# A change to a kernel

A Trainium2 kernel in Tile. Each change is traced through the code before it is run; then its result is given, and at the end why.

## The inputs

From the reference program:

~~~python
D_MODEL = 2048
BATCH = 1
SEQ = 256
DEPTH = 2
GRID_W = 64
CTX_LEN = 256
N_BRANCH = 4
BRANCH_W = 512
HEAD_DIM = 64
NA_HEADS = BRANCH_W // HEAD_DIM
NA_WIN_ROWS = 8
NA_WIN_COLS = 16
POOL_SIZES = (2, 4, 8, 16)
POOL_GROUP = BRANCH_W // len(POOL_SIZES)
GQA_Q_HEADS = BRANCH_W // HEAD_DIM
GQA_KV_HEADS = 2
Q_BLOCK = 128
ROPE_THETA = 10000.0
CONV_WIDTH = 31
EPS = 1e-6
PROJ_PARTS = (
    ("a_k", BRANCH_W), ("a_v", BRANCH_W),
    ("c_k", GQA_KV_HEADS * HEAD_DIM), ("c_v", GQA_KV_HEADS * HEAD_DIM),
    ("a_q", BRANCH_W), ("c_q", BRANCH_W),
    ("a_gate", BRANCH_W), ("b_in", BRANCH_W), ("b_gate", BRANCH_W),
    ("c_gate", BRANCH_W), ("d_glu", 2 * BRANCH_W), ("d_gate", BRANCH_W),
    ("merge", N_BRANCH * D_MODEL),
)
KV_COLS = 2 * BRANCH_W + 2 * GQA_KV_HEADS * HEAD_DIM
IN_COLS = sum(w for _, w in PROJ_PARTS)
kernel_name = "hybrid_parallel_gated_diffusion_block"
_drawn_inputs = setup_inputs
def setup_inputs(seed: int = 0) -> dict:
    key = jax.random.key(seed)
    ks = jax.random.split(key, 24)
    f = jnp.float32
    nrm = lambda k, shape, s: jax.random.normal(k, shape, f) * s
    return {
        "x": nrm(ks[0], (BATCH, SEQ, D_MODEL), 1.0),
        "c": nrm(ks[1], (BATCH, D_MODEL), 1.0),
        "ctx": nrm(ks[2], (BATCH, CTX_LEN, D_MODEL), 1.0),
        "c_ctx": nrm(ks[3], (D_MODEL,), 1.0),
        "w_ada": nrm(ks[4], (DEPTH, D_MODEL, 3 * D_MODEL), D_MODEL ** -0.5),
        "b_ada": nrm(ks[5], (DEPTH, 3 * D_MODEL), 0.01),
        "g_pre": 1.0 + nrm(ks[6], (DEPTH, D_MODEL), 0.05),
        "g_post": 1.0 + nrm(ks[7], (DEPTH, D_MODEL), 0.05),
        "w_in": nrm(ks[8], (DEPTH, D_MODEL, IN_COLS), D_MODEL ** -0.5),
        "na_rpb": nrm(ks[9], (DEPTH, NA_HEADS, 2 * NA_WIN_ROWS - 1, 2 * NA_WIN_COLS - 1), 0.1),
        "pool_w": nrm(ks[10], (DEPTH, len(POOL_SIZES), POOL_GROUP, POOL_GROUP), POOL_GROUP ** -0.5),
        "pool_scale": 1.0 + nrm(ks[11], (DEPTH, BRANCH_W), 0.1),
        "q_norm": 1.0 + nrm(ks[12], (DEPTH, HEAD_DIM), 0.05),
        "k_norm": 1.0 + nrm(ks[13], (DEPTH, HEAD_DIM), 0.05),
        "conv_w": nrm(ks[14], (DEPTH, CONV_WIDTH, BRANCH_W), CONV_WIDTH ** -0.5),
        "conv_b": nrm(ks[15], (DEPTH, BRANCH_W), 0.01),
        "conv_ln_g": 1.0 + nrm(ks[16], (DEPTH, BRANCH_W), 0.05),
        "conv_ln_b": nrm(ks[17], (DEPTH, BRANCH_W), 0.01),
        "conv_pw": nrm(ks[18], (DEPTH, BRANCH_W, BRANCH_W), BRANCH_W ** -0.5),
        "w_branch": nrm(ks[19], (DEPTH, N_BRANCH, BRANCH_W, D_MODEL), BRANCH_W ** -0.5),
        "w_out": nrm(ks[20], (DEPTH, D_MODEL, D_MODEL), D_MODEL ** -0.5),
    }
def setup_inputs(seed=0):
    import zlib
    import numpy as np
    out = dict(_drawn_inputs(seed))
    spreads = {}
    factors = {'b_ada': 3.121,
     'na_rpb': 8.0,
     'q_norm': 8.0,
     'k_norm': 8.0,
     'conv_b': 8.0,
     'conv_ln_g': 2.957,
     'conv_ln_b': 8.0}
    for name, (base, spread) in spreads.items():
        noise = np.random.default_rng([zlib.crc32(name.encode()), seed]).standard_normal(out[name].shape)
        drawn = base * np.exp(spread * noise) if base else spread * noise
        out[name] = __import__('jax').numpy.asarray(drawn.astype(out[name].dtype))
    for name, factor in factors.items():
        out[name] = (out[name] * factor).astype(out[name].dtype)
    return out
~~~

## The kernel

This version passes the check below. Parts that the changes do not touch are left out, as marked.

~~~python
from contextlib import ExitStack
from collections import deque
import numpy as np
import concourse.bass as bass
import concourse.tile as tile
from concourse import mybir
from concourse._compat import with_exitstack
F32 = mybir.dt.float32
F32R = mybir.dt.float32r
AF = mybir.ActivationFunctionType
ALU = mybir.AluOpType
AX = mybir.AxisListType
D = 2048
NK = 16
# ... lines 15 to 41 left out
CST = {}
# ... lines 43 to 48 left out
class Step:
    __slots__ = ("unit", "half", "mm", "post", "pre", "pulls", "again", "cap")
    def __init__(self, unit, half, mm, post=None, pre=None, pulls=("", ""), again=False, cap=1.9):
        self.unit, self.half, self.mm, self.post, self.pre = unit, half, mm, post, pre
        self.pulls, self.again, self.cap = pulls, again, cap
class Unit:
    def __init__(self, src, widths, raw="raw", split="w", keep=False):
        self.src, self.widths, self.keep = src, widths, keep
        self.rpool, self.spool = raw, split
        self.raw = None
        self.hi = {}
        self.lo = {}
class Kernel:
# ... lines 62 to 68 stand in the diff
        self.tc, self.nc, self.a, self.out = tc, tc.nc, a, out
        nc = tc.nc
        self.V, self.S, self.T, self.G = nc.vector, nc.scalar, nc.tensor, nc.gpsimd
        pool = lambda n, b, **k: ctx.enter_context(tc.tile_pool(name=n, bufs=b, **k))
        self.cp = pool("const", 1)
        self.rp = pool("raw", self.NRAW)
        self.hp = pool("whi", self.NHI)
        self.lp = pool("wlo", self.NLO)
# ... lines 77 to 81 left out
        self.units = []
# ... lines 83 to 89 left out
    def u(self, p="u", dt=F32):
        return self.up.tile([128, 512], dt, name=self.nm(p), tag="u")
    def us(self, n, T, p="u", dt=F32):
        if T == 512:
            return [self.u(p, dt)[:, :] for _ in range(n)]
        r = []
        while len(r) < n:
# ... lines 97 to 101 left out
    def sm(self, n):
        return self.sp.tile([128, 64], F32, name=self.nm("sm"), tag="sm")[:, 0:n]
    def const(self, name, w, dt=F32):
        return self.cp.tile([128, w], dt, name=name)
    def defer(self, fn):
        self.dq.append(fn)
    def flush(self):
        q, self.dq = self.dq, []
        for fn in q:
            fn()
# ... lines 112 to 118 left out
    def split(self, hi, lo, src, lag=False):
        self.S.copy(hi, src)
        sub = lambda: self.V.tensor_tensor(lo, src, hi.bitcast(F32), ALU.subtract)
        self.defer(sub) if lag else sub()
    def mm3(self, out, wh, wl, xh, xl, first, last):
        mm = self.T.matmul
        mm(out, wh, xh, start=first, stop=False)
        mm(out, wh, xl, start=False, stop=False)
        mm(out, wl, xh, start=False, stop=last)
    def cst(self, l, name, i=0, n=1):
        o, _ = CST[name]
        return self.cs[:, l * NCST + o + i:l * NCST + o + i + n]
    def rstd(self, src, n, inv):
        V = self.V
        v, s, r, t = (self.sm(n) for _ in range(4))
        V.tensor_scalar(v, src, inv, EPS, ALU.mult, ALU.add)
# ... lines 135 to 141 left out
    def tok_sums(self, acc, T, out):
        accs = acc if isinstance(acc, list) else [acc]
        for j in range(T // 128):
            for i, a in enumerate(accs):
                self.T.matmul(out[:, 2 * j:2 * j + 2], a[:, j * 128:(j + 1) * 128], self.ones[:, 0:2],
                              start=i == 0, stop=i == len(accs) - 1)
    def tok_bcast(self, r, T, out, step=2):
        for j in range(T // 128):
            self.T.matmul(out[:, j * 128:(j + 1) * 128], r[:, step * j:step * j + 1].to_broadcast([128, 128]),
                          self.ident, is_transpose=True)
    def add(self, unit, half, mm, **k):
        if unit not in self.units[-2:]:
            self.units.append(unit)
        self.prog.append(Step(unit, half, mm, **k))
    def later(self, d, fn):
        self.later_q.append([self.j + d, fn])
    def pull(self, q):
        i = 0
        while i < len(q):
# ... lines 161 to 166 left out
            if not light:
                break
        return i > 0
    def need(self, fn, what):
        n = 0
        if not fn():
            self.flush()
        while not fn():
            assert self.pull(self.side) or self.pull(self.back), what
            self.flush()
            n += 1
        if n:
            self.log.append((self.j, what, n))
# ... lines 180 to 197 stand in the diff
            if i >= len(prog) or i > self.j + (self.LOOK if self.j > self.SLOW else 1) or prog[i].unit.raw is None:
                return False
            if prog[i].again or prog[i].unit.spool == "u":
                return True
            return len({(id(p.unit), p.half) for p in prog[self.j:i + 1] if p.unit.spool == "w"}) <= n
        def piece(i, pool, n, dt_op):
            x, h = prog[i].unit, prog[i].half
            w, o = x.widths[h], sum(x.widths[:h])
            if x.spool == "w":
                t = [pool.tile([128, 1024], F32R, name=self.nm(n), tag=n)[:, 0:w]]
            else:
                t = [self.u(n, F32R)[:, 0:512] for _ in range(w // 512)]
            w //= len(t)
            for k, d in enumerate(t):
                dt_op(d, x.raw[:, o + k * w:o + (k + 1) * w], k)
            return t
        def hi_op(i):
# ... lines 215 to 233 stand in the diff
                while nh <= nl or (nh == nl + 1 and ahead(nh, self.NHI)):
                    hi_op(nh)
                    nh += 1
                lo_op(nl)
                nl += 1
            for fn in post:
                fn()
            post = []
            due = [f for f in self.later_q if f[0] <= self.j]
            self.later_q = [f for f in self.later_q if f[0] > self.j]
            for _, fn in due:
                fn()
            if st.pre:
                st.pre()
            hi, lo = st.unit.hi[st.half], st.unit.lo[st.half]
            if st.again or not st.unit.keep:
                del st.unit.hi[st.half], st.unit.lo[st.half]
            if st.unit.spool == "w":
                hi, lo = hi[0], lo[0]
            self.cap = st.cap
            for part in range(2):
                if part:
                    self.flush()
# ... lines 257 to 262 stand in the diff
        for fn in post:
            fn()
        self.flush()
        return self.log
    def setup(self):
        nc, a, V, S = self.nc, self.a, self.V, self.S
        self.cs = self.const("cs", 2 * NCST)
        self.ct = self.const("ct", 32)
        self.ident = self.const("ident", 128)
        self.onesr = self.const("onesr", 128, F32R)
        self.ones = self.const("ones", 128)
        self.perm = self.const("perm", 128)
        self.hsum = self.const("hsum", 50, F32R)
        self.row1 = self.const("row1", 32, F32R)
        self.sx = self.const("sx", 8)
        self.zs = self.const("zs", 8)
# ... lines 279 to 285 stand in the diff
        for k in range(NK):
            t = self.u("x")
            nc.sync.dma_start(t, a["xT"][k])
            self.x.append(t)
        for i, n in enumerate(("ident", "cst", "perm")):
            nc.sync.dma_start(self.cs if n == "cst" else getattr(self, n), a[n])
# ... lines 292 to 305 stand in the diff
            S.activation(t, self.x[k], AF.Square)
            if k:
                V.tensor_tensor(sq, sq, t, ALU.add)
            else:
                sq = t
        st = {}
        def sums():
            p = st["p"] = self.ps()
            self.tok_sums(sq, 512, p)
        def rstd():
            V.tensor_copy(self.sx, st["p"][:, 0:8])
            st["r"] = self.rstd(self.sx, 8, 1.0 / D)
        def bcast():
            p = st["p"] = self.ps()
            self.tok_bcast(st["r"], 512, p)
        def copy():
# ... lines 322 to 335 stand in the diff
            V.tensor_scalar(self.hlf[:, l * 132 + 124:l * 132 + 132], self.cst(l, "ln_g", 0, 8), 0.5, None, ALU.mult)
    def mod_cols(self, l, k, scale, shift):
        ab = self.ab[l].rearrange("p (k c s) -> p k c s", c=2, s=2)
        self.V.tensor_scalar(ab[:, k, 0, :], scale, self.cst(l, "b_scale", k), self.cst(l, "g_pre", k),
                             ALU.add, ALU.mult)
        self.V.tensor_scalar(ab[:, k, 1, :], shift, self.cst(l, "b_shift", k), None, ALU.add)
    def modulate(self, l, k, s, out, xn):
        ab = self.ab[l].rearrange("p (k c s) -> p k c s", c=2, s=2)
        self.S.activation(out, xn, AF.Identity, scale=ab[:, k, 0, s:s + 1], bias=ab[:, k, 1, s:s + 1])
    def startup(self):
        V, S, T = self.V, self.S, self.T
        self.hh, self.hl = [None] * NK, [None] * NK
        def build(k):
            xn = self.x[k]
            for s in range(2):
                self.modulate(0, k, s, xn[:, s * 256:(s + 1) * 256], xn[:, s * 256:(s + 1) * 256])
            hi, lo = self.u("hh", F32R), self.u("hl", F32R)
            self.split(hi, lo, xn, lag=True)
# ... lines 354 to 386 stand in the diff
                    self.later(2 + i, lambda i=i: build(2 * g + i))
            return post
        pk = {}
        def kout(k, h):
            def mm(hi, lo, part):
                for c in (((0, 1), (2, 3)), ((4, 5), (6,)))[h][part]:
                    if k == 0:
                        pk[c] = self.ps("pk")
                    s = slice((c - 4 * h) * 128, (c - 4 * h + 1) * 128)
                    self.mm3(pk[c], hi[:, s], lo[:, s], self.hh[k][0], self.hl[k][0], k == 0, k == 15)
            return mm
        def kpost():
            for c, (n, i) in enumerate(KO[0]):
# ... lines 400 to 409 stand in the diff
                    x = Unit(self.a[f"wk0{h}"][k], [512 - 128 * h], raw="u")
                    self.add(x, 0, kout(k, h), post=kpost if k == 15 and h else None)
                    yield
        ks = add_k()
# ... lines 414 to 420 stand in the diff
    def store(self, l, n, i, p):
        V, S = self.V, self.S
        L = self.L
        T = L["T"] if n not in ("a_k", "a_v", "c_k", "c_v") else 512
        p = p[:, 0:T]
        if n.endswith("_gate"):
            b = n[0]
            t = self.slot(b + "g", i, T)
# ... lines 429 to 443 left out
        else:
            t = self.slot(n, i, T)
            S.copy(t, p)
            L[n, i] = t
    def slot(self, key, i, T, dt=F32):
# ... lines 449 to 455 left out
    def try_gate(self, b, i):
        L = self.L
        if (b, i) in L["gate"] and (b, i) in L["outr"] and (b, i) not in L["done"]:
            t = L["gate"].pop((b, i))
# ... lines 460 to 465 left out
    def proj_mm(self, box, xh, xl, T, half, nk=8):
        def mm(hi, lo, part):
            if half == 0 and part == 0:
                box.append(self.ps("pm"))
            XH, XL = xh(), xl()
            for i in range(part * nk // 2, (part + 1) * nk // 2):
                k = half * nk + i
                s = slice(i * 128, (i + 1) * 128)
                o = 0
                n = len(XH[k])
                for e, (ph, pl) in enumerate(zip(XH[k], XL[k])):
                    w = ph.shape[-1]
                    wh, wl = (hi[:, s], lo[:, s]) if not isinstance(hi, list) else (
                        t[i // 4][:, i % 4 * 128:i % 4 * 128 + 128] for t in (hi, lo))
                    self.mm3(box[0][:, o:o + w], wh, wl, ph, pl, k == 0 and e == 0,
                             k == 2 * nk - 1 and e == n - 1)
                    o += w
        return mm
    def pool_task(self, l):
        L, V, S, T = self.L, self.V, self.S, self.T
# ... lines 486 to 489 left out
        inv = [self.u("inv") for _ in range(2)]
# ... lines 491 to 494 left out
        self.split(ph, pl, pw, lag=True)
# ... lines 496 to 500 left out
        def finish(g, acc):
            d = {}
            def parts():
                d["h"], d["l"] = self.us(1, W, "dh", F32R)[0], self.us(1, W, "dl", F32R)[0]
                self.split(d["h"], d["l"], acc, lag=True)
            def mm():
                d["p"] = self.ps()[:, 0:W]
                s = slice(g * 128, (g + 1) * 128)
                self.mm3(d["p"], ph[:, s], pl[:, s], d["h"], d["l"], True, True)
            def evac():
                o = self.slot("ob", g, W)
                S.activation(o, d.pop("p"), AF.Copy, scale=self.cst(l, "pool_scale", g))
                self.defer(lambda: self.out_ready("b", g, o))
            return deque([lambda: None, parts, lambda: None, lambda: None, mm, evac])
        self.spent = 0
        for g, ksz in enumerate(POOLS):
            src = L.pop(("b_in", g))
            acc = self.us(1, W, "pacc")[0]
            a3 = acc.rearrange("p (s t) -> p s t", s=ns)
            u3 = src.rearrange("p (s t) -> p s t", s=ns)
            V.tensor_copy(acc, src)
            for d in range(-(ksz // 2), ksz - ksz // 2):
                if d == 0:
                    continue
                lo, hi = max(0, -d), min(256, 256 - d)
                V.tensor_tensor(a3[:, :, lo:hi], a3[:, :, lo:hi], u3[:, :, lo + d:hi + d], ALU.add)
# ... lines 527 to 535 left out
            V.tensor_tensor(acc, acc, src, ALU.subtract)
# ... lines 537 to 539 left out
        while any(fins):
            tick()
            yield
    def conv_task(self, l):
        L, V, S, T = self.L, self.V, self.S, self.T
# ... lines 545 to 550 left out
        while self.busy:
            self.pull(self.back)
            yield
        for i in range(4):
            src = L.pop(("du", i))
            acc = self.slot("cacc", i, W)
            a3 = acc.rearrange("p (s t) -> p s t", s=ns)
            u3 = src.rearrange("p (s t) -> p s t", s=ns)
            c = i * TAPS + TAPS // 2
            V.tensor_scalar(acc, src, hlf[:, c:c + 1], self.cst(l, "conv_b", i), ALU.mult, ALU.add)
            for j in range(TAPS):
# ... lines 562 to 564 left out
                lo, hi = max(0, -d), min(256, 256 - d)
                c = i * TAPS + j
                V.scalar_tensor_tensor(a3[:, :, lo:hi], u3[:, :, lo + d:hi + d], hlf[:, c:c + 1], a3[:, :, lo:hi],
# ... lines 568 to 578 left out
        self.split(th, tl, t, lag=True)
# ... lines 580 to 582 left out
        T.matmul(p, self.onesr, th, start=True, stop=False)
        T.matmul(p, self.onesr, tl, start=False, stop=True)
# ... lines 585 to 599 left out
        r = self.rstd(p[:, 0:W // 64], W // 64, 1.0 / 512)
# ... lines 601 to 607 left out
        for i in range(7):
# ... lines 609 to 615 left out
            if 0 <= i - 3 < 4:
                self.split(sh[i - 3], sl[i - 3], accs[i - 3], lag=True)
# ... lines 618 to 625 left out
    def conv_pw(self, l):
        x = Unit(self.a["convpw"][l], [1024, 1024])
        def mm(half):
            def f(hi, lo, part):
                L = self.L
                W = L["T"]
                c = 2 * half + part
                if c == 0:
                    self.need(lambda: "conv" in L, "conv")
                sh, sl = L["conv"]
                p = L["cp", c] = self.ps()[:, 0:W]
                for k in range(4):
                    s = slice((part * 4 + k) * 128, (part * 4 + k + 1) * 128)
                    self.mm3(p, hi[:, s], lo[:, s], sh[k], sl[k], k == 0, k == 3)
            return f
        def post(half):
            def f():
                L = self.L
                for c in (2 * half, 2 * half + 1):
                    o = self.slot("od", c, L["T"])
                    self.S.activation(o, L.pop(("cp", c)), AF.Copy, scale=0.5)
# ... lines 647 to 650 left out
        for half in range(2):
            self.add(x, half, mm(half), post=post(half))
    def attn(self, units):
        n = len(units)
        at = lambda i: units[i] if 0 <= i < n else None
        units[0]["prep"][0]()
        yield
        units[0]["prep"][1]()
# ... lines 659 to 687 left out
    def att_s(self, x):
        q, kd, kl = (x["pair"][n][x["row"] // 64] for n in ("q", "kd", "kl"))
        if x["lat"]:
            ss = [self.ps("s")[:, :] for _ in range(2)]
# ... lines 692 to 700 left out
    def stack(self, src, w):
        r = self.us(2, w, "qs", F32R)
        for h, t in enumerate(r):
            a, b = slice(64 * h, 64 * h + 64), slice(64 - 64 * h, 128 - 64 * h)
            self.S.copy(t[a], src[a])
            self.defer(lambda t=t, a=a, b=b: self.V.tensor_tensor(t[b], src[a], t[a].bitcast(F32), ALU.subtract))
        return r
    def double(self, src):
        kd, kl = [self.u("kd", F32R) for _ in range(2)], [self.u("kl", F32R) for _ in range(2)]
        for h in range(2):
            a, b = slice(64 * h, 64 * h + 64), slice(64 - 64 * h, 128 - 64 * h)
            for o in (a, b):
                self.S.copy(kd[h][o], src[a])
            def low(t=kd[h], a=a, b=b, d=kl[h]):
                for o in (a, b):
                    self.V.tensor_tensor(d[o], src[a], t[a].bitcast(F32), ALU.subtract)
            self.defer(low)
        return kd, kl
    def vstack(self, p3, h):
        t = self.u("vs", F32R)
        t3 = t.rearrange("p (t f) -> p t f", t=4)
        self.split(t3[:, :, 0:64], t3[:, :, 64:128], p3[:, :, h * 64:(h + 1) * 64], lag=True)
        return [t[:, k * 128:(k + 1) * 128] for k in range(4)]
    def att_soft(self, x):
        V, S = self.V, self.S
        ss = x.pop("ss")
        st = x["st"] = self.sm(8)
        b = x["pair"].get("bias") if x["lat"] else None
        P = x["P"] = self.us(2, 512 if x["lat"] else 256, "P")
        for t in range(2):
            if b:
                V.scalar_tensor_tensor(ss[t][:, 0:256], b[x["row"] // 64][:, t * 256:(t + 1) * 256], 8.0,
                                       ss[t][:, 0:256], ALU.mult, ALU.add)
            V.tensor_reduce(st[:, t:t + 1], ss[t], axis=AX.X, op=ALU.max)
            V.tensor_scalar(st[:, 2 + t:3 + t], st[:, t:t + 1], -0.125, None, ALU.mult)
            S.activation(P[t], ss[t], AF.Exp, scale=0.125, bias=st[:, 2 + t:3 + t], accum_out=st[:, 4 + t:5 + t])
    def att_norm(self, x):
        st, P = x.pop("st"), x["P"]
        self.V.reciprocal(st[:, 6:8], st[:, 4:6])
        for t in range(2):
            self.S.activation(P[t], P[t], AF.Copy, scale=st[:, 6 + t:7 + t])
    def att_tr(self, x, c):
        o = 256 * c if x["lat"] else 0
        p = x["pt", c] = self.ps("pt")
        for k in range(2):
            for t in range(2):
                self.T.matmul(p[:, k * 256 + t * 128:k * 256 + t * 128 + 128],
                              x["P"][t][:, o + k * 128:o + (k + 1) * 128], self.ident, is_transpose=True)
        if c:
            del x["P"]
    def att_ev(self, x, c):
        x["th", c], x["tl", c] = self.u("th", F32R), self.u("tl", F32R)
        self.split(x["th", c], x["tl", c], x.pop(("pt", c)), lag=True)
    def att_pv(self, x):
        p = x["o"] = self.ps("o")[:, 0:256]
        vs = x["pair"]["vs"][x["row"] // 64]
# ... lines 757 to 763 left out
    def att_out(self, x):
        b, i = x["out"]
        p = x.pop("o")
# ... lines 767 to 771 left out
        r = slice(x["row"], x["row"] + 64)
        o = 0 if x["lat"] else 256
        t = self.us(1, 256, "oo")[0]
        self.S.copy(t[0:64, :], p[64:128, :])
        def add():
            self.V.tensor_tensor(L[key][r, o:o + 256], p[0:64, :], t[0:64, :], ALU.add)
            L["cnt", b, i] += 1
            if L["cnt", b, i] == 2 * L["T"] // 256:
                self.out_ready(b, i, L.pop(key))
# ... lines 781 to 785 left out
    def units_a(self, l):
# ... lines 787 to 789 left out
        for p in range(4):
            pair = {}
            def prep(p=p, pair=pair):
                pair["bias"] = [self.load_bias(l, 2 * p + h) for h in range(2)]
                pair["q"] = self.stack(L.pop(("a_q", p)), W)
                pair["kd"], pair["kl"] = self.double(L.pop(("a_k", p)))
# ... lines 796 to 800 left out
            for h in range(2):
                for lat in ([True, False] if W == 512 else [True]):
                    r.append(dict(pair=pair, row=64 * h, lat=lat, out=("a", p), prep=f))
                    f = None
        return r
    def tok_major(self, v):
        p = self.ps("vt")
        for t in range(4):
            s = slice(t * 128, (t + 1) * 128)
            self.T.matmul(p[:, s], v[:, s], self.ident, is_transpose=True)
# ... lines 811 to 813 left out
    def attn_c(self, l):
        L, V, S, T = self.L, self.V, self.S, self.T
# ... lines 816 to 818 left out
        he, hexp = [self.u("he") for _ in range(2)], [self.u("hexp", F32R) for _ in range(2)]
        for i in range(2):
            self.nc.sync.dma_start(he[i][0:10, 0:384], self.a["hexp"][i])
        src = [L.pop(("c_k", 0))] + [L.pop(("c_q", i)) for i in range(4)]
# ... lines 823 to 826 left out
        def square(i):
            t = self.us(1, wd[i], "sq")[0]
            S.activation(t, src[i], AF.Square)
            sq[i] = self.us(1, wd[i], "sqh", F32R)[0], self.us(1, wd[i], "sql", F32R)[0]
            self.split(*sq[i], t, lag=True)
        def sums(i):
            for e, t in enumerate(sq.pop(i)):
                T.matmul(ss[0:10, 0:wd[i]], self.hsum[:, 10 * i:10 * i + 10], t, start=i == 0 and e == 0,
                         stop=i == 4 and e == 1)
        for todo in ((0, 1), (2, 3), (4,), ()):
# ... lines 837 to 840 left out
            for i in todo:
                sums(i)
        yield
        v, q, r, h = (self.u("rr") for _ in range(4))
# ... lines 845 to 848 left out
        for i in range(2):
            S.copy(hexp[i][0:10, 0:384], he[i][0:10, 0:384])
# ... lines 851 to 858 left out
        self.split(rh, rl, r, lag=True)
# ... lines 860 to 868 left out
        def norm(i):
            V.scalar_tensor_tensor(src[i], src[i], gs[i], pe.pop(i), ALU.mult, ALU.mult)
        def turn(i):
            p = pr[i] = self.ps("pr")[:, 0:256]
            T.matmul(p, self.perm, src[i][:, 0:256], start=True, stop=True)
        def rope(i):
            t = src[i][:, 0:256]
            z = self.us(1, 256, "rz")[0]
            V.tensor_tensor(z, pr.pop(i), tab[:, 256:512], ALU.mult)
# ... lines 878 to 880 left out
        for i in range(10):
            for d, fn in ((0, expand), (1, norm), (3, turn), (5, rope)):
                if 0 <= i - d < 5:
                    fn(i - d)
            if i == 6:
                kd, kl = self.double(src[0])
            if i == 8:
                vt = self.tok_major(L.pop(("c_v", 0)))
            yield
        vv = [self.vstack(vt.rearrange("p (t f) -> p t f", t=4), g) for g in range(2)]
        src.pop(0)
        yield
        us = []
        for q in range(4):
            g = q // 2
            pair = dict(kd=[kd[g]] * 2, kl=[kl[g]] * 2, vs=[vv[g]] * 2)
            def prep(q=q, pair=pair):
                pair["q"] = self.stack(src[q], W)
                src[q] = None
            f = (prep, lambda: None)
            for h in range(2):
                for lat in ([True, False] if W == 512 else [True]):
                    us.append(dict(pair=pair, row=64 * h, lat=lat, out=("c", q), prep=f))
                    f = None
        yield from self.attn(us)
    def ada_task(self, kind):
        V, T = self.V, self.T
        n, g0, streams, l = {"g0": (4, 0, 2, 0), "ss1": (8, 4, 2, 1), "g1": (4, 12, 1, 1)}[kind]
        todo = [(g, rb) for g in range(n) for rb in range(NK)]
        q = deque()
        def load():
            if todo and todo[0][0] == g:
                rb = todo.pop(0)[1]
                t = self.u("aw")
                self.nc.sync.dma_start(t, self.a["adaD"][g0 + g, rb])
# ... lines 916 to 918 left out
        def finish(g, accs):
            parts = []
            def hi():
                for a in accs:
                    parts.append((self.u("ah", F32R), self.u("al", F32R)))
                    self.split(*parts[-1], a, lag=True)
            def sums():
                nonlocal rows
                if rows is None:
                    rows = self.ps("rows")
                for s, p in enumerate(parts):
                    m = g * streams + s
                    for e, t in enumerate(p):
                        T.matmul(rows[0:16, :], self.row1[:, 15 - m:31 - m], t, start=m + e == 0,
                                 stop=m + 1 == n * streams and e == 1)
            return [hi, lambda: None, lambda: None, sums]
        for g in range(n):
            while self.hold:
                yield
            self.busy = True
# ... lines 939 to 962 left out
        row = self.u("row")
# ... lines 964 to 969 left out
        pc = self.ps()
        for j in range(4):
            T.matmul(pc[:, 16 * j:16 * j + 16], row[0:16, j * 128:(j + 1) * 128], self.ident[0:16, 0:16],
                     is_transpose=True)
# ... lines 974 to 987 left out
    def layer_proj(self, l, parts):
        rate = self.rate
        for n, i in parts:
# ... lines 991 to 1004 left out
            def post(n=n, i=i, box=box):
# ... lines 1006 to 1016 left out
    def values(self, l, g):
        x = Unit(self.a["wv"][4 * l + g], [1024, 1024])
        def mm(half):
            def f(hi, lo, part):
                L = self.L
                k = 4 * g + 2 * half + part
                if k == 0:
                    L["pv"] = [self.ps("pv") for _ in range(4)]
                w = slice(part * 512, part * 512 + 512)
                for t in range(4):
                    n = self.hh[k][0].shape[-1] // 128
                    c = slice(t % n * 128, t % n * 128 + 128)
                    self.mm3(L["pv"][t], self.hh[k][t // n][:, c], self.hl[k][t // n][:, c], hi[:, w], lo[:, w],
                             k == 0, k == NK - 1)
            return f
        def post():
# ... lines 1033 to 1041 left out
        for half in range(2):
            self.add(x, half, mm(half), pulls=self.rate[l, "kv"], post=post if g == 3 and half else None)
    def layer_merge(self, l):
        T = 512 if l == 0 else 256
        V, S = self.V, self.S
# ... lines 1047 to 1049 left out
        for bi, b in enumerate(MORDER[l]):
# ... lines 1051 to 1053 left out
            def begin(b=b, o=o):
# ... lines 1055 to 1058 left out
                for i in range(4):
                    src = L["outr"].pop((nm, i))
# ... lines 1061 to 1064 left out
            def branch(f0, o=o, bp=bp):
                def mm(hi, lo, c):
                    p = self.ps("pb")[:, 0:T]
                    for k in range(4):
                        s = slice((c * 4 + k) * 128, (c * 4 + k + 1) * 128)
                        self.mm3(p, hi[:, s], lo[:, s], o["h"][k], o["l"][k], k == 0, k == 3)
                    bp[f0 + c] = p
# ... lines 1072 to 1086 left out
            for f in range(NK):
                if (bi, f) == CONV_AT[l]:
                    self.conv_pw(l)
                x = Unit(self.a["wm"][self.wi], [1024, 1024])
                self.wi += 1
                box = []
                for half in range(2):
                    self.add(x, half, self.proj_mm(box, xh, xl, T, half),
                             pre=begin if f == 0 and half == 0 else None,
                             post=(lambda f=f, box=box, evac=evac: evac(f, box)) if half and f % 2 else None,
                             pulls=self.rate[l, "m", bi], cap=0.8 if l else 1.9)
                if f % 2 == 0:
                    xb = Unit(self.a["wb"][self.bi], [1024])
                    self.bi += 1
                    self.add(xb, 0, branch(f), pulls=self.rate[l, "m", bi], post=lambda f=f, box=box, evac=evac: evac(f, box))
    def tok_mm(self, box, xs, k0):
        def mm(hi, lo, part):
            k = k0 + part
            if k == 0:
                box.append([self.ps("pm") for _ in range(2)])
            w = slice(part * 512, part * 512 + 512)
            h, l = (x[k] for x in xs())
            for t in range(2):
                c = slice(t * 128, t * 128 + 128)
                self.mm3(box[0][t], h[:, c], l[:, c], hi[:, w], lo[:, w], k == 0, k == NK - 1)
        return mm
    def merge_tok(self):
        V, S = self.V, self.S
        y = self.yt = [[None] * 4 for _ in range(2)]
        self.yh, self.yl = [None] * NK, [None] * NK
        hs = lambda: [[t[0] for t in self.hh], [t[0] for t in self.hl]]
        for bi, b in enumerate(MORDER[1]):
# ... lines 1119 to 1121 left out
            def begin(b=b, o=o):
# ... lines 1123 to 1126 left out
                for i in range(4):
                    src = L["outr"].pop((nm, i))
                    o["h"].append(self.slot("osh" + nm, i, 256, F32R))
                    o["l"].append(self.slot("osl" + nm, i, 256, F32R))
                    self.split(o["h"][i], o["l"][i], src)
            def branch(half, q, o=o):
                def mm(hi, lo, part):
                    k = 2 * half + part
                    if k == 0:
                        q.extend(self.ps("pb") for _ in range(2))
                    w = slice(part * 512, part * 512 + 512)
                    for t in range(2):
                        c = slice(t * 128, t * 128 + 128)
                        self.mm3(q[t], o["h"][k][:, c], o["l"][k][:, c], hi[:, w], lo[:, w], k == 0, k == 3)
                return mm
            def gate(box, ts):
                for p in box.pop():
# ... lines 1144 to 1146 left out
            def evac(F, ts, q, bi=bi):
# ... lines 1148 to 1158 left out
                if bi == 3:
                    for i in range(2):
                        self.later(2 + i, lambda i=i: self.feat_major(F, i))
            for F in range(4):
# ... lines 1163 to 1165 left out
                for e in range(4):
                    x = Unit(self.a["wt"][self.ti], [1024, 1024])
                    self.ti += 1
                    for half in range(2):
                        self.add(x, half, self.tok_mm(box, hs, 4 * e + 2 * half),
                                 pre=begin if F == 0 and e == 3 and half == 0 else None,
                                 post=(lambda box=box, ts=ts, gate=gate: gate(box, ts)) if e == 3 and half else None,
                                 pulls=self.rate[1, "m", bi], cap=0.8)
                x = Unit(self.a["wbt"][4 * bi + F], [1024, 1024])
                for half in range(2):
                    self.add(x, half, branch(half, q), pulls=self.rate[1, "m", bi],
                             post=(lambda F=F, ts=ts, q=q, evac=evac: evac(F, ts, q)) if half else None)
    def feat_major(self, F, i):
        p = self.ps("yt")
        for e in range(2):
            for t in range(2):
                c = (2 * i + e) * 128
                self.T.matmul(p[:, e * 256 + t * 128:e * 256 + t * 128 + 128], self.yt[t][F][:, c:c + 128], self.ident,
                              is_transpose=True)
        h, l = self.u("yh", F32R), self.u("yl", F32R)
        self.split(h, l, p, lag=True)
# ... lines 1187 to 1189 left out
    def out_tok(self):
        V, S = self.V, self.S
        self.zt = [[None] * 4 for _ in range(2)]
# ... lines 1193 to 1196 left out
        def evac(F, box):
            if F == 2:
                t = self.sm(1)
                S.activation(t, self.ones[:, 0:1], AF.Sqrt)
            for t, p in enumerate(box.pop()):
# ... lines 1202 to 1207 left out
        for F in range(4):
            box = []
            for e in range(4):
                x = Unit(self.a["wot"][4 * F + e], [1024, 1024])
                for half in range(2):
                    self.add(x, half, self.tok_mm(box, ys, 4 * e + 2 * half), pulls=("", ""),
                             pre=begin if F == 0 and e == 0 and half == 0 else None,
                             post=(lambda F=F, box=box: evac(F, box)) if e == 3 and half else None)
    def tail_tok(self):
        V = self.V
        ss = self.sm(2)
        for t in range(2):
            V.tensor_reduce(ss[:, t:t + 1], self.zs[:, 4 * t:4 * t + 4], axis=AX.X, op=ALU.add)
        r = self.rstd(ss, 2, 1.0 / D)
# ... lines 1222 to 1226 left out
    def x1_task(self):
        while not self.x1_done:
            yield
        r = [[None] * 4 for _ in range(2)]
        for F in range(4):
            for t in range(2):
                p = self.ps("xt")
                for i in range(4):
                    o = i % 2 * 256 + t * 128
                    self.T.matmul(p[:, i * 128:i * 128 + 128], self.x1[2 * F + i // 2][:, o:o + 128], self.ident,
                                  is_transpose=True)
                yield
                r[t][F] = self.u("xt")
                self.S.copy(r[t][F], p)
        self.x1t = r
    def gate_rows(self, row):
        self.ggb = []
        for F in range(4):
# ... lines 1245 to 1247 left out
            self.T.matmul(p, self.ident[0:16, F:F + 1].to_broadcast([16, 128]), row[0:16, :], start=True, stop=True)
# ... lines 1249 to 1253 left out
    def ysplit(self, l, k):
        T = 512 if l == 0 else 256
        self.yh[k], self.yl[k] = self.slot("yh", k, T, F32R), self.slot("yl", k, T, F32R)
        self.split(self.yh[k], self.yl[k], self.y[l][k], lag=True)
        self.y[l][k] = None
    def layer_out(self, l):
        T = 512 if l == 0 else 256
        S = self.S
        zg = self.zg[l] = [[None] * (NK // 2) for _ in range(2)]
        def begin():
            self.hh = self.hl = None
            self.sums = {}
# ... lines 1266 to 1274 left out
        def evac(f, box, streams):
            p = box.pop()
            if f == 12:
                t = self.sm(1)
# ... lines 1279 to 1284 left out
            if l and f == NK - 1:
                self.sums["last"] = sq
            else:
                self.sum_up("zz", 256 * streams[0], sq)
            for i, s in enumerate(streams):
# ... lines 1290 to 1307 left out
        def steps(x, f, streams, again):
# ... lines 1309 to 1314 left out
            for half in range(2):
                self.add(x, half, self.proj_mm(box, yh, yl, T, half), again=again,
                         pre=begin if f == 0 and half == 0 else None,
                         post=(lambda: evac(f, box, streams)) if half else None,
                         pulls=("s", "s") if again else ("", "b") if l == 0 else ("", ""))
        kept = {}
        for f in range(NK):
            keep = l == 0 and f >= self.KEPT
            x = Unit(self.a["wm"][self.wi], [1024, 1024], keep=keep, split="w" if f == NK - 1 or not keep else "u")
# ... lines 1324 to 1333 left out
    def sum_up(self, key, o, t):
        n = t.shape[-1]
        if key in self.sums:
            a = self.sums[key][:, o:o + n]
            self.defer(lambda: self.V.tensor_tensor(a, a, t, ALU.add))
        else:
            self.sums[key] = t
    def tail0(self):
        V, S = self.V, self.S
        self.new_layer(1)
        zg, sums, G = self.zg[0], self.sums, NK // 2
        self.x1 = [None] * G
        self.hh, self.hl = [[] for _ in range(NK)], [[] for _ in range(NK)]
        two = lambda t: t.rearrange("p (i t) -> p i t", i=2)
        both = lambda r: r.unsqueeze(1).to_broadcast([128, 2, 256])
        def residual(s, g, R):
            x, z = self.u("x1"), zg[s][g]
            V.tensor_tensor(two(z), two(z), both(R), ALU.mult)
            V.tensor_tensor(x, self.xr.pop((g, s)), z, ALU.add)
# ... lines 1353 to 1357 left out
        def build(s, g):
            t = xn.pop((s, g))
# ... lines 1360 to 1362 left out
            hi, lo = self.u("hh", F32R), self.u("hl", F32R)
            self.split(hi, lo, t, lag=True)
            for i in range(2):
                self.hh[2 * g + i].append(hi[:, i * 256:i * 256 + 256])
                self.hl[2 * g + i].append(lo[:, i * 256:i * 256 + 256])
        def lat_task():
            self.need(lambda: "ss1" in self.ada_done, "ada 1")
# ... lines 1370 to 1374 left out
            self.tok_sums(sums["zz"], 256, p)
            self.tok_sums(sums["xz"], 512, p[:, 4:12])
            r = self.rstd(p[:, 0:4], 4, 1.0 / D)
            t = self.sm(4)
# ... lines 1379 to 1382 left out
            r2 = self.rstd(t, 4, 1.0 / D)
# ... lines 1384 to 1403 left out
        def ctx_task():
# ... lines 1405 to 1407 left out
            self.tok_sums(sums["zz"][:, 256:512], 256, p)
            yield
            r = self.rstd(p[:, 0:4], 4, 1.0 / D)
# ... lines 1411 to 1415 left out
            S.copy(R, p[:, 0:256])
            yield
            xs, sq = [], []
            for g in range(G + 2):
# ... lines 1420 to 1426 left out
                if g > 2:
                    V.tensor_tensor(sq[0], sq[0], sq.pop(1), ALU.add)
# ... lines 1429 to 1433 left out
            t = self.sm(4)
            S.copy(t, p[:, 4:8])
            V.tensor_tensor(t, t, p[:, 0:4], ALU.add)
            r = self.rstd(t, 4, 1.0 / D)
# ... lines 1438 to 1443 left out
            S.copy(R2, p[:, 0:256])
# ... lines 1445 to 1456 left out
    def start1(self):
        pk = {}
        def kout(k):
            def mm(hi, lo, part):
                for c in range(4 * part, 4 * part + 4):
                    if k == 0 and c % 2 == 0:
                        pk[c // 2] = self.ps("pk")
                    s = slice(c * 128, (c + 1) * 128)
                    o = pk[c // 2][:, (c % 2) * 256:(c % 2) * 256 + 256]
                    self.mm3(o, hi[:, s], lo[:, s], self.hh[k][0], self.hl[k][0], k == 0 and c % 2 == 0,
                             k == 15 and c % 2 == 1)
            return mm
        def post():
            for c, (n, i) in enumerate(KO[1]):
# ... lines 1471 to 1479 left out
        for g in range(8):
            x = Unit(self.a["wk1"][g], [1024, 1024])
            for half in range(2):
                k = 2 * g + half
                self.add(x, half, kout(k), pre=lambda k=k: pre(k), post=post if k == 15 else None, pulls=("", ""))
    def new_layer(self, l):
        self.L = dict(T=512 if l == 0 else 256, gate={}, outr={}, done=set())
    def build(self):
# ... lines 1488 to 1494 left out
        self.hold = self.busy = False
# ... lines 1496 to 1522 left out
def layout(inp):
# ... lines 1524 to 1530 left out
    for l in range(2):
        sh, sc, ga = np.split(inp["b_ada"][l], 3)
        cw = inp["conv_w"][l].reshape(TAPS, 4, 128).transpose(2, 1, 0).reshape(128, 4 * TAPS)
        cst += [_cols(sc), _cols(sh), _cols(ga), _cols(inp["g_pre"][l]), _cols(inp["g_post"][l]),
# ... lines 1535 to 1543 left out
    a["ada0"] = np.concatenate([ada_cols(0, pair(g)).reshape(4, 4, 128, 512).transpose(0, 2, 1, 3).reshape(4, 128, 2048)
# ... lines 1545 to 1553 left out
    for l in range(2):
        wm.append(_tiles(w_in[l], [col(n, i) for n, i in PROJ[l] if n != "a_v"]))
        for bi, b in enumerate(MORDER[l]):
# ... lines 1557 to 1568 left out
    rows = np.concatenate([np.split(inp["b_ada"][1], 3)[2], inp["g_post"][1]]).reshape(8, 1, 512)
# ... lines 1570 to 1580 left out
    st = np.clip(qc - 8, 0, 48)
    ok = (kc >= st) & (kc < st + 16)
# ... lines 1583 to 1585 left out
    a["ident"] = np.eye(128, dtype=f32)
# ... lines 1587 to 1589 left out
            perm[m + 16, m] = -1.0
        else:
            perm[m - 16, m] = 1.0
    a["perm"] = perm
    hsum = np.zeros((128, 5, 10), f32)
    for i in range(5):
        for h in range(2):
            hsum[64 * h:64 * h + 64, i, h + (2 * i - 2 if i else 8)] = 1.0
# ... lines 1598 to 1603 stand in the diff
    t = np.arange(256)
    freqs = f32(10000.0) ** (-np.arange(16, dtype=f32) / f32(16))
    d = np.arange(128) % 64
    pos = np.where((d < 32)[:, None], (t // 64)[None, :], (t % 64)[None, :]).astype(f32)
    ang = pos * freqs[d % 16][:, None]
    a["rope"] = np.concatenate([np.cos(ang), np.sin(ang)], 1).astype(f32)
    inv = []
    for ksz in POOLS:
        lo = np.clip(t - ksz // 2, 0, 255)
        hi = np.clip(t + ksz - 1 - ksz // 2, 0, 255)
        inv.append(np.tile((f32(1) / (hi - lo + 1).astype(f32))[None, :], (128, 1)))
# ... lines 1615 to 1630 left out
~~~

## The check

Each version is built for the chip and then run in the instruction-level simulator with its race detector on. The run must end, and the outputs must be finite and agree with the reference within bounds. A version can fail by a data race, a semaphore race, a deadlock, NaN or inf, wrong values, a read of memory that it has not written, or a refusal by the build. The simulator fills memory that was never written with NaN and refuses most reads of bytes that still belong to an earlier tile. Tile gives a tile its slot at its first write; tiles of one tag take their slots in the order in which the code first writes them, while other ready work may be reordered; a deadlock over slots is found when the kernel is built.

## Change 1, to the kernel above

~~~diff
--- before.py
+++ after.py
@@ -62,7 +62,8 @@
     NU = 73
     NRAW = 3
     NHI, NLO, LOOK = 4, 3, 3
-    SLOW = 12
+    NF = 6
+    SLOW = 6
     KEPT = 14
     EARLY = (6, 14)
     def __init__(self, ctx, tc, a, out):
@@ -180,18 +181,27 @@
     def raw_dma(self, i):
         x = self.units[i]
         n = sum(x.widths)
+        if x.rpool == "f":
+            x.raw = [self.u("aw") for _ in range(4)]
+            for k, t in enumerate(x.raw):
+                self.nc.sync.dma_start(t, x.src[:, k * 512:k * 512 + 512])
+            return
         x.raw = self.u("raw") if x.rpool == "u" else self.rp.tile([128, 2048], F32, name=self.nm("raw"), tag="raw")
         self.nc.sync.dma_start(x.raw[:, 0:n], x.src)
     def run(self):
         self.log = []
         prog = self.prog
         left = {id(x): len(x.widths) for x in self.units}
-        nd, nh, nl, busy = 3, 0, 0, 3
+        nd, nh, nl, busy, full = 4, 0, 0, 0, 4
         post = []
         def dmas():
-            nonlocal nd, busy
-            while nd < len(self.units) and (self.units[nd].rpool == "u" or busy < self.NRAW):
-                busy += self.units[nd].rpool != "u"
+            nonlocal nd, busy, full
+            while nd < len(self.units):
+                p = self.units[nd].rpool
+                if p == "raw" and busy == self.NRAW or p == "f" and full == self.NF:
+                    break
+                busy += p == "raw"
+                full += p == "f"
                 self.raw_dma(nd)
                 nd += 1
         def ahead(i, n):
@@ -215,19 +225,26 @@
             x, h = prog[i].unit, prog[i].half
             if prog[i].again:
                 return
+            if x.rpool == "f":
+                x.hi[h] = x.raw
+                return
             x.hi[h] = piece(i, self.hp, "wh", lambda d, r, k: self.S.copy(d, r))
         def lo_op(i):
             nonlocal busy
             x, h = prog[i].unit, prog[i].half
             if prog[i].again:
                 return
+            if x.rpool == "f":
+                x.lo[h] = None
+                return
             x.lo[h] = piece(i, self.lp, "wl", lambda d, r, k: self.V.tensor_tensor(
                 d, r, x.hi[h][k].bitcast(F32), ALU.subtract))
             left[id(x)] -= 1
             if not left[id(x)]:
-                busy -= x.rpool != "u"
+                busy -= x.rpool == "raw"
                 dmas()
         self.setup()
+        dmas()
         for self.j, st in enumerate(prog):
             self.flush()
             while ahead(nl, self.NLO) or nl <= self.j:
@@ -257,6 +274,9 @@
                 for c in st.pulls[part]:
                     self.pull(self.side if c == "s" else self.back)
                 st.mm(hi, lo, part)
+            if st.unit.rpool == "f":
+                full -= 1
+                dmas()
             if st.post:
                 post.append(st.post)
         self.flush()
@@ -279,7 +299,7 @@
         self.ab = [self.const(f"ab{l}", 64) for l in range(2)]
         self.gg = [self.const(f"gg{l}", 32) for l in range(2)]
         self.sc = self.const("sc", 32)
-        self.sc4 = self.const("sc4", 64, F32R)
+        self.sel = self.const("sel", 2)
         self.hlf = self.const("hlf", 2 * (4 * TAPS + 8))
         nc.sync.dma_start(self.ct, a["cT"])
         self.x = []
@@ -292,14 +312,15 @@
             self.raw_dma(i)
         hsum = self.u("heads")
         nc.sync.dma_start(hsum[:, 0:96], a["hsum"])
+        self.raw_dma(3)
         V.memset(self.ones, 1.0)
         th = self.sm(32)
         S.activation(th, self.ct, AF.Tanh, scale=0.5)
         V.scalar_tensor_tensor(self.sc, th, 1.0, self.ct, ALU.add, ALU.mult)
         V.tensor_scalar(self.sc, self.sc, 0.5, None, ALU.mult)
-        s4 = self.sc4.rearrange("p (n h) -> p n h", h=2)
-        V.tensor_copy(s4[:, :, 0], self.sc)
-        V.tensor_tensor(s4[:, :, 1], self.sc, s4[:, :, 0].bitcast(F32), ALU.subtract)
+        self.scz = self.u("scz")
+        V.memset(self.scz, 0.0)
+        V.tensor_copy(self.scz.rearrange("p (n c) -> p n c", c=32)[:, :, 0:2], self.sc.rearrange("p (n c) -> p n c", c=2))
         sq = None
         for k in range(NK):
             t = self.u("sq")
@@ -322,14 +343,15 @@
             self.R = self.u("R")
             S.copy(self.R, st.pop("p"))
         self.j = 0
-        for i, fn in zip((0, 2, 4, 5), (sums, rstd, bcast, copy)):
+        for i, fn in zip((0, 1, 2, 3), (sums, rstd, bcast, copy)):
             self.later(i, fn)
         V.tensor_copy(self.onesr, self.ones)
-        self.later(4, lambda: self.setup_consts(hsum))
+        self.later(2, lambda: self.setup_consts(hsum))
     def setup_consts(self, hsum):
         V = self.V
         V.tensor_copy(self.hsum, hsum[:, 0:50])
         V.tensor_copy(self.row1, hsum[:, 64:96])
+        V.tensor_copy(self.sel, hsum[:, 50:52])
         for l in range(2):
             V.tensor_scalar(self.cst(l, "b_scale", 0, 16), self.cst(l, "b_scale", 0, 16), 1.0, None, ALU.add)
             V.tensor_scalar(self.hlf[:, l * 132:l * 132 + 124], self.cst(l, "conv_w", 0, 124), 0.5, None, ALU.mult)
@@ -354,33 +376,30 @@
             self.hh[k], self.hl[k] = [hi[:, :]], [lo[:, :]]
             self.x[k] = None
         pa = {}
-        def ada(g, q, half):
-            def mm(hi, lo, i):
-                if q == 0 and half == 0 and i == 0:
+        def ada(g, q):
+            def mm(hi, lo, part):
+                if part:
+                    return
+                if q == 0:
                     pa[g] = self.ps("pa")
-                rb = 4 * q + 2 * half + i
-                w = self.sc4[:, 4 * rb:4 * rb + 4]
-                T.matmul(pa[g][0:4, :], w, hi[i], start=rb == 0, stop=False)
-                T.matmul(pa[g][0:4, :], w, lo[i], start=False, stop=rb == 15)
+                for i in range(4):
+                    rb = 4 * q + i
+                    T.matmul(pa[g][32 * i:32 * i + 32, :], self.scz[:, 32 * rb:32 * rb + 32], hi[i], start=q == 0,
+                             stop=q == 3)
             return mm
         def ada_post(g):
             def post():
                 row = self.u("row")
-                S.copy(row[0:4, :], pa.pop(g)[0:4, :])
+                S.copy(row, pa.pop(g))
                 def cols():
                     pc = self.ps()
                     for j in range(4):
-                        T.matmul(pc[:, 4 * j:4 * j + 4], row[0:4, j * 128:(j + 1) * 128], self.ident[0:4, 0:4],
-                                 is_transpose=True)
+                        T.matmul(pc[:, 2 * j:2 * j + 2], row[:, j * 128:(j + 1) * 128], self.sel, start=True, stop=True)
                     for i in range(2):
                         V.tensor_tensor(self.x[2 * g + i], self.x[2 * g + i], self.R, ALU.mult)
                     def mods():
-                        t = self.sm(16)
-                        V.tensor_copy(t, pc[:, 0:16])
-                        t4 = t.rearrange("p (j s h) -> p j s h", s=2, h=2)
-                        V.tensor_tensor(t4[:, :, :, 0], t4[:, :, :, 0], t4[:, :, :, 1], ALU.add)
                         for i in range(2):
-                            self.mod_cols(0, 2 * g + i, t4[:, 2 * i, :, 0], t4[:, 2 * i + 1, :, 0])
+                            self.mod_cols(0, 2 * g + i, pc[:, 4 * i:4 * i + 2], pc[:, 4 * i + 2:4 * i + 4])
                     self.defer(mods)
                 self.later(1, cols)
                 for i in range(2):
@@ -400,10 +419,8 @@
                 self.store(0, n, i, pk[c])
             self.side.append(self.pool_task(0))
         def add_ada(g, q):
-            x = Unit(self.a["ada0"][4 * g + q], [1024, 1024], split="u")
-            for half in range(2):
-                last = q == 3 and half == 1
-                self.add(x, half, ada(g, q, half), post=ada_post(g) if last else None)
+            x = Unit(self.a["ada0"][4 * g + q], [2048], raw="f", split="u")
+            self.add(x, 0, ada(g, q), post=ada_post(g) if q == 3 else None)
         def add_k():
             for k in range(NK):
                 for h in range(2):
@@ -414,7 +431,7 @@
         for g in range(8):
             for q in range(4):
                 add_ada(g, q)
-                for _ in range((0, 1, 0, 3)[q] if g else 0):
+                for _ in range(((0, 0, 0, 0), (0, 0, 1, 3), (0, 1, 1, 2), (0, 1, 0, 3))[min(g, 2) + g // 7][q]):
                     next(ks)
         for _ in ks:
             pass
@@ -1598,6 +1615,8 @@
     a["hsum"] = np.zeros((128, 96), f32)
     a["hsum"][:, 0:50] = hsum.reshape(128, 50)
     a["hsum"][:, 64 + 15] = 1.0
+    for i in range(2):
+        a["hsum"][i::32, 50 + i] = 1.0
     hexp = np.zeros((10, 768), f32)
     hexp[:, 0:640] = hsum.transpose(2, 1, 0).reshape(10, 640)
     a["hexp"] = hexp.reshape(10, 2, 384).transpose(1, 0, 2)
~~~

### Trace

1. Hunks, in order.
 - Constants: `NF = 6` is added, `SLOW` goes 12 to 6.
 - `raw_dma`/`run`: a new kind "f" puts four `u` tiles per unit in place of one `raw` tile. The counter `full` is added, and `nd, busy` start at 4, 0.
 - `hi_op`/`lo_op`: "f" units hand on `x.raw` and `None`. The `busy` rule changes, a `dmas()` follows `setup()`, and `full -= 1` follows each "f" step.
 - `setup`: `sc4` goes; `sel` (2 columns) and `scz` (a `u` tile) come. A fourth load is added and the `later` offsets shrink.
 - `startup`: the ada matmuls become fp32 over four column tiles, the column step becomes a matmul with `sel`, and `mods` reads PSUM directly.
 - `add_ada`: one step per unit; the k interleave changes.
 - `layout`: columns 50 and 51 of `hsum` are filled.

2. Load bookkeeping. Do `nd = 4` and `full = 4` match what was loaded? `self.raw_dma(3)` joins the setup loop over `i`, which loads units 0..2, as the old `nd = 3` also says. The call `dmas()` then loads ada4 and ada5 and breaks at ada6 with `full == 6`. After ada0's step, `full` is 5 and ada6 loads. In the middle, after ada m, ada m+6 loads with every k unit before it. After ada25, ada31 loads, then the remaining k units, then three `raw` units (`busy` 0 to 3). No step reaches a unit whose `raw` is None. `full -= 1` sits in `run` itself, and `dmas` declares it nonlocal. Closed.

3. Data path of an "f" unit. `x.hi[h] = x.raw` gives four [128,512] F32 tiles and `x.lo[h] = None`; `del st.unit.hi[st.half], st.unit.lo[st.half]` finds both keys. With `split="u"`, `hi[0]` is not taken, so `hi[i]` is chunk i. The old index was rb = 4q + 2·half + i at column half·1024 + i·512; the new one is rb = 4q + i at column i·512. These agree.

4. Stationary operand. `self.scz` is wholly zeroed by `V.memset(self.scz, 0.0)`, then columns 32n and 32n+1 take `sc[:, 2n:2n+2]`, n = 0..15. The old `sc4` slice 4rb..4rb+4 held sc columns 2rb and 2rb+1 in two parts, so the streams match. Both operands are fp32, so dropping the low part loses nothing.

5. Accumulation. Tile i writes `pa[g][32 * i:32 * i + 32, :]` with `start=q == 0`. Does tile 1's start clear tile 0's bits in the same bank? The Trainium skill's PSUM page gives the zero region as bank × the quadrants written, and says groups in different quadrants are independent. Four starts at q=0 touch four quadrants; q=1..3 add to their own. The TensorE page admits output start partitions 0/32/64/96 as column tiles, and the row tile is the full 128 in every case, so the warning about different row tiles sharing a bank does not apply. M = 32 fills each quadrant, so all 128 rows of `pa[g]` are written before `S.copy(row, pa.pop(g))`.

6. Column step. The output pc[m, 2j+s] is the sum over p of row[p, 128j+m]·sel[p, s]. `a["hsum"][i::32, 50 + i] = 1.0` marks rows s, 32+s, 64+s and 96+s, the four partials of stream s. The other rows are finite zeros. `start=True` for each j clears bits in the bank but not data, and nothing accumulates afterwards. Scale takes columns 4i..4i+2 (j = 2i) and shift 4i+2..4i+4 (j = 2i+1), the same j as the old `t4`. VectorE has one PSUM tensor input in each `mod_cols` instruction and its scalars lie in SBUF, which is legal.

7. Are `sel` and `R` written before their use? `setup_consts` runs at step 2 and `copy` of R at step 3. The g=0 post runs at step 4, `cols` at 5, `mods` in the flush between parts of step 5, and the builds at 6 and 7. The +1 on `b_scale` at step 2 also precedes `mods`. `hsum` is loaded for columns 0:96, which includes 50:52. Closed.

8. Is `hh[k]` built before `kout(k, h)`? Steps: ada6 is 6, k(0,0) 7, ada7 8, k(0,1) 9, k(1,0) 10, k(1,1) 11. hh[0] comes at 6 and hh[1] at 7. For g=1: post 9, cols 10, builds 11 and 12; k(2,0) runs at 14. A middle group: ada11 at 17, builds 20 and 21, k(4,0) at 22. The last, with ada31 at step e: builds at e+3 and e+4. k(12,1), k(13,0) and k(13,1) take e+1..e+3, k(14,0) takes e+4 and k(15,0) e+6; hh[14] comes at e+3 and hh[15] at e+4. Due work runs before `st.mm`. The interleave sums to 28, and four k units are left for the tail. It holds.

9. PSUM slots. The seven `pk` tiles live from k=0 to the end, leaving one of eight banks if each `ps` tile is a bank. In g=2: pa[2] is evacuated at 18, pc is written and read at 19, and pa[3] is first written at 20. With only two trailing k units this is tight, yet strictly sequential. In g=1, pa[1] is evacuated at the head of step 9, before k(0,1) takes its three banks; pc comes at 10 and pa[2] at 12. Around g=0 (steps 4..6) only pa[0], pa[1] and pc are live. At the end, pc at e+2 is the only extra bank. No cycle.

10. `u` slots, 73. The worst printed point is after ada25: ada26..31 take 24. The remaining k raws are 32−20 = 12, since `dmas` does not cap kind "u". hh/hl for groups 0..5 take 24, x tiles 12..15 take 4, and `scz` and `R` take 2. The total is 66. A `row` or a build's transient adds one to three, and at that time the "f" count is already falling by 4 per ada step. At setup: x 16, f 24, hsum, scz, R and a few sq, about 46. Held Python references do not keep a slot, because a tile is released after its last accessor. What follows startup allocates the same `u` tiles as before, as the diff does not touch it. Suspicion of a slot deadlock closes, provided the left-out projection units use the default `raw` pool.

11. `SLOW = 6` lets k units be split up to three steps ahead sooner. The "w" limit in `ahead`, the distinct count `<= n`, still bounds whi and wlo to 4 and 3. No other printed line reads `sc4`; parts of `ada_task` are left out.

12. Weighing. The riskiest new access is the set of four groups sharing bank `pa[g]`, closed by the quadrant-wise zero region and by `start=q == 0` once per quadrant. Next are the `u` count of 66 plus transients against 73, and the single spare PSUM bank, whose tiles follow each other in code order. The remaining doubt is a builder check on fp32 column tiles at partition 96. No printed line leads to a failure, so the forecast is a pass.

Verdict before the run: it passes the check (chance of passing: 82 in 100).

### Result

The version passed the check. It also gave the right result on a Trainium2 chip.

## Why change 1 passed

A near version read memory that it had not written, or went out of bounds:

~~~text
RuntimeError: Attempt to read data for sbuf tensor hl329_1302 (id: 325) accessed memory that's potentially conflicting with
  - aw234_868 (line 92, id: 237)
~~~

From that version to this one:

~~~diff
--- before.py
+++ after.py
@@ -432,5 +432,5 @@
             for q in range(4):
                 add_ada(g, q)
-                for _ in range(((0, 0, 0, 0), (0, 0, 1, 3), (0, 1, 1, 2))[min(g, 2)][q]):
+                for _ in range(((0, 0, 0, 0), (0, 0, 1, 3), (0, 1, 1, 2), (0, 1, 0, 3))[min(g, 2) + g // 7][q]):
                     next(ks)
         for _ in ks:
~~~

The tightest place is `build`: it runs `self.split(hi, lo, xn, lag=True)`, so `hh` is copied at the head of the step but the `hl` subtract goes to `defer` and is issued only at `if part: self.flush()`. Part 0 of the same step therefore comes before it, and `kout` reads `self.hl[k][0]` already in part 0. Code rule: `kout(k, 0)` must come at least one step after `build(k)`.

With `ada31` at step e, its post runs at e+1, `cols` at e+2, `build(14)` at e+3 and `build(15)` at e+4. Row `(0, 1, 0, 3)` puts three k steps after `ada31`, namely k(12,1), k(13,0) and k(13,1). So k(14,0) falls on e+4, after the subtract of e+3, and k(15,0) on e+6.

The near version kept `(0, 1, 1, 2)` for the last group: the same 28 k units, but two after `ada31`, so k(14,0) falls on e+3. Its part 0 reads `hl[14]` before any write. The message names an `hl` tile whose bytes conflict with `aw234_868`, an earlier ada load. It does not name the reading instruction; the step count makes k(14,0) the likely one.

The trace in hindsight. Step 8 decided the ordering and its numbers recount correctly: k(0,0) at 7 after `build(0)` at 6, k(14,0) at e+4 after `build(14)` at e+3. Its ground "Due work runs before `st.mm`" covers only `hh`; it never follows `lag=True`, where `hl` appears at the flush before part 1. The one-step margin that the near version lost was thus not seen as the risk, and step 12 ranked PSUM groups and slot counts higher.

Steps 2 and 10 rest partly on left-out lines: the later units' pool. The pass settles those for this version, as well as the builder doubt about fp32 column tiles at partition 96 and the slot and bank totals.

To carry over. When a change reorders steps whose operands are split with `lag=True`, count the step in which the deferred low half is issued, and check that a first reader in part 0 lies in a later step, for the last group as well as the first.
